# A change to a kernel

A Trainium2 kernel in raw Bass. Each change is traced through the code before it is run; then its result is given, and at the end why.

## The inputs

From the reference program:

~~~python
D_MODEL = 1024
BATCH = 1
SEQ = 512
DEPTH = 2
DEC_BATCH = 1
DEC_SEQ = 32
PAST_LEN = 128
CHUNK = 64
BAND_CHUNKS = 8
HEAD_DIM = 64
A_HEADS = 8
B_HEADS = 8
B_KEY_DIM = 64
B_VAL_DIM = 64
D_A = A_HEADS * HEAD_DIM
D_B = B_HEADS * B_KEY_DIM
AB_IN = 3 * D_A + 4 * D_B
REL_CLIP = 128
HGRN_BLOCK = 16
CONV_WIDTH = 3
N_GROUPS = 4
EXPERTS_PER_GROUP = 8
N_EXPERTS = N_GROUPS * EXPERTS_PER_GROUP
TOP_K_IN_GROUP = 2
D_EXPERT = 256
N_AB = (DEPTH + 1) // 2
N_C = DEPTH // 2
RMS_EPS = 1e-6
NEG_INF = -1e30
kernel_name = "chunk_band_hgrn2_shortconv_hmoe_step"
_drawn_inputs = setup_inputs
def setup_inputs(seed: int = 0) -> dict:
    key = jax.random.key(seed)
    ks = jax.random.split(key, 32)
    f32 = jnp.float32
    nrm = lambda k, shape, scale: jax.random.normal(k, shape, f32) * scale
    L_A = min(BAND_CHUNKS * CHUNK, PAST_LEN)
    return {
        "x_prompt": nrm(ks[0], (BATCH, SEQ, D_MODEL), 1.0),
        "x_sample": nrm(ks[1], (DEC_BATCH, DEC_SEQ, D_MODEL), 1.0),
        "cache_a_k": nrm(ks[2], (N_AB, DEC_BATCH, L_A, A_HEADS, HEAD_DIM), 1.0),
        "cache_a_v": nrm(ks[3], (N_AB, DEC_BATCH, L_A, A_HEADS, HEAD_DIM), 1.0),
        "state_hgrn": nrm(ks[4], (N_AB, DEC_BATCH, B_HEADS, B_KEY_DIM, B_VAL_DIM), 0.3),
        "state_conv": nrm(ks[5], (N_C, DEC_BATCH, CONV_WIDTH - 1, D_MODEL), 0.5),
        "norm_mix": 1.0 + nrm(ks[6], (DEPTH, D_MODEL), 0.01),
        "norm_ffn": 1.0 + nrm(ks[7], (DEPTH, D_MODEL), 0.01),
        "w_in_ab": nrm(ks[8], (N_AB, D_MODEL, AB_IN), D_MODEL ** -0.5),
        "w_out_ab": nrm(ks[9], (N_AB, D_A + D_B, D_MODEL), (D_A + D_B) ** -0.5),
        "q_norm": 1.0 + nrm(ks[10], (N_AB, HEAD_DIM), 0.01),
        "k_norm": 1.0 + nrm(ks[11], (N_AB, HEAD_DIM), 0.01),
        "rel_bias": nrm(ks[12], (N_AB, A_HEADS, 2 * REL_CLIP + 1), 0.1),
        "hgrn_lb_logits": nrm(ks[13], (N_AB + 1, D_B), 0.5),
        "hgrn_out_norm": 1.0 + nrm(ks[14], (N_AB, D_B), 0.01),
        "w_in_c": nrm(ks[15], (N_C, D_MODEL, 3 * D_MODEL), D_MODEL ** -0.5),
        "conv_w": nrm(ks[16], (N_C, CONV_WIDTH, D_MODEL), CONV_WIDTH ** -0.5),
        "w_out_c": nrm(ks[17], (N_C, D_MODEL, D_MODEL), D_MODEL ** -0.5),
        "w_group": nrm(ks[18], (DEPTH, D_MODEL, N_GROUPS), D_MODEL ** -0.5),
        "b_group": nrm(ks[19], (DEPTH, N_GROUPS), 0.01),
        "w_expert": nrm(ks[20], (DEPTH, D_MODEL, N_EXPERTS), D_MODEL ** -0.5),
        "b_expert": nrm(ks[21], (DEPTH, N_EXPERTS), 0.01),
        "w1": nrm(ks[22], (DEPTH, N_EXPERTS, D_MODEL, D_EXPERT), D_MODEL ** -0.5),
        "w3": nrm(ks[23], (DEPTH, N_EXPERTS, D_MODEL, D_EXPERT), D_MODEL ** -0.5),
        "w2": nrm(ks[24], (DEPTH, N_EXPERTS, D_EXPERT, D_MODEL), D_EXPERT ** -0.5),
    }
def setup_inputs(seed=0):
    import zlib
    import numpy as np
    out = dict(_drawn_inputs(seed))
    spreads = {}
    factors = {}
    for name, (base, spread) in spreads.items():
        noise = np.random.default_rng([zlib.crc32(name.encode()), seed]).standard_normal(out[name].shape)
        drawn = base * np.exp(spread * noise) if base else spread * noise
        out[name] = __import__('jax').numpy.asarray(drawn.astype(out[name].dtype))
    for name, factor in factors.items():
        out[name] = (out[name] * factor).astype(out[name].dtype)
    return out
~~~

## The kernel

This version passes the check below. Parts that the changes do not touch are left out, as marked.

~~~python
from contextlib import ExitStack
import numpy as np
import concourse.bass as bass
from concourse import mybir
F32 = mybir.dt.float32
F32R = mybir.dt.float32r
BF16 = mybir.dt.bfloat16
I32 = mybir.dt.int32
U32 = mybir.dt.uint32
ALU = mybir.AluOpType
ACT = mybir.ActivationFunctionType
AX = mybir.AxisListType
P = 128
D = 1024
KT = D // P
SEQ, DEC, PAST = 512, 32, 128
T = SEQ + DEC
NC = 5
ROWS = [128, 128, 128, 128, 32]
HALF = T // 2
NH, HD = 8, 64
DA = NH * HD
CH = 64
REL = 128
BLK = 16
# ... lines 26 to 35 left out
GROUPS = [4, 3, 5, 6, 0, 1, 2]
HG = DA // 2
# ... lines 38 to 48 left out
def hmoe_step(nc, x_prompt, x_sample, cache_a_k, cache_a_v, state_hgrn, state_conv, norm_mix, norm_ffn,
              w_in_ab, w_out_ab, q_norm, k_norm, rel_bias, hgrn_lb_logits, hgrn_out_norm, w_in_c, conv_w,
# ... lines 51 to 57 left out
    def sem(name):
        return ctx.enter_context(nc.semaphore(name))
    with ctx:
# ... lines 61 to 89 left out
        hss = small("hss", 2 * NH)
        hms = small("hms", 2 * NH)
        hrs = small("hrs", 2 * NH)
        rsum = small("rsum", NC * NH)
        rinv = small("rinv", 2 * NH)
        nmaxs = small("nmaxs", NC * NH)
        dec = small("dec", 2 * 4 * NPR)
        oss = small("oss", NH)
        oms = small("oms", NH)
        ors = small("ors", NH)
# ... lines 100 to 109 left out
        RING = 36
# ... lines 111 to 115 left out
        MISC = 169
        wab = [at(f"wab{s}", RING + 16 * s, [P, KT, HG]) for s in range(3)]
        wab_lo = [at(f"wab_lo{s}", RING + 16 * s, [P, KT, HG], F32R) for s in range(3)]
        wab_hi = [at(f"wab_hi{s}", RING + 16 * s + 8, [P, KT, HG], F32R) for s in range(3)]
        xc_hi = at("xc_hi", 152, [P, KT, T], F32R)
        xp_lo = at("xp_lo", MISC + 20, [P, KT, T], F32R)
        HI = RING + 48
# ... lines 123 to 125 left out
        rel = at("rel", HI + 11, [NH, 2 * REL + 1])
        rev = at("rev", HI + 12.5, [NH, 640])
# ... lines 128 to 137 left out
        bias = at("bias", RING + 32, [P, NH, 512])
# ... lines 139 to 154 left out
        qsq = [at(f"qsq{i}", 149 + i, [P, HG]) for i in range(2)]
# ... lines 156 to 204 left out
        cv = at("cv", 197, [P, T])
        hist = at("hist", 21.5, [P, KT, 2])
        tails = at("tails", 21.625, [P, 2, KT, 2])
        banks = ctx.enter_context(nc.psum_tensor("banks", [P, 8, 512], F32))
        bank = [banks[:, i, :] for i in range(8)]
        revs_dram = nc.dram_tensor("rev_bias_copies", [NH, 32, 640], F32, kind="Internal").ap()
        x_dram = [nc.dram_tensor(f"x_rows{i}", [T, D], F32, kind="Internal").ap() for i in range(2)]
        y_dram = [nc.dram_tensor(f"y_rows{i}", [2 * T * 2, 512], F32, kind="Internal").ap() for i in range(2)]
        tab_mm = sem("tab_mm"); rev_ok = sem("rev_ok")
        gmix_in = sem("gmix_in"); gffn_in = sem("gffn_in"); tab_in = sem("tab_in");
        pool_c = sem("pool_c"); const_ok = sem("const_ok")
        h_ok = sem("h_ok")
        sq_done = sem("sq_done"); rt_ok = sem("rt_ok")
        xn_ok = sem("xn_ok"); xt_mm = sem("xt_mm"); xt_a = sem("xt_a"); xt_d = sem("xt_d")
        dch = sem("dch"); ach = sem("ach")
        wab_in = [sem(f"wab_in{s}") for s in range(3)]
        w_hi = sem("w_hi"); w_lo = sem("w_lo")
        z_hi = sem("z_hi"); z_lo = sem("z_lo")
        z_mm = sem("z_mm"); z_free = [sem(f"z_free{b}") for b in range(4)]
        f_ok = sem("f_ok"); ln_ok = sem("ln_ok"); cum_ok = sem("cum_ok"); exp_ok = sem("exp_ok")
        hg_ok = sem("hg_ok")
        qsq_ok = sem("qsq_ok"); qms_ok = sem("qms_ok"); qrt_ok = sem("qrt_ok"); qk_ok = sem("qk_ok")
        v_ok = sem("v_ok"); out_dma = sem("out_dma"); sh_out = sem("sh_out"); qkT_mm = sem("qkT_mm"); qkT_ok = sem("qkT_ok")
        rb_dma = sem("rb_dma"); bias_in = sem("bias_in");
        cache_in = sem("cache_in"); kc_mm = sem("kc_mm"); kc_ok = sem("kc_ok"); st_in = sem("st_in")
        ko_mm = sem("ko_mm"); ko_ok = sem("ko_ok"); a_mm = sem("a_mm"); a_ok = sem("a_ok")
        u_mm = sem("u_mm"); st_ok = sem("st_ok"); o_mm = sem("o_mm"); osq_ok = sem("osq_ok"); hms_ok = sem("hms_ok")
        zt_ok = sem("zt_ok"); zt_mm = sem("zt_mm"); orms_ok = sem("orms_ok"); zB_ok = sem("zB_ok")
        s_mm = sem("s_mm"); s_ok = sem("s_ok"); p_ok = sem("p_ok"); pT_mm = sem("pT_mm")
        pT_a = sem("pT_a"); pT_d = sem("pT_d"); pv_mm = sem("pv_mm"); dg_ok = sem("dg_ok"); rb_mm = sem("rb_mm"); rb_ok = sem("rb_ok"); zn_ok = sem("zn_ok")
        zAh_ok = sem("zAh_ok"); zA_ok = sem("zA_ok")
        wo_in = [sem(f"wo_in{s}") for s in range(3)]
        op_mm = sem("op_mm"); op_add = sem("op_add")
        wr_in = sem("wr_in"); lg_mm = sem("lg_mm"); lg_ok = sem("lg_ok"); ge_ok = sem("ge_ok"); lgT_ok = sem("lgT_ok")
        ex_ok = sem("ex_ok")
        msk_ok = sem("msk_ok"); rk_mm = sem("rk_mm"); rk_ok = sem("rk_ok"); tb_mm = sem("tb_mm"); x_out = sem("x_out"); cm_mm = sem("cm_mm"); cnt_ok = sem("cnt_ok")
        w13_in = [sem(f"w13_in{s}") for s in range(6)]
        w2_in = [sem(f"w2_in{s}") for s in range(6)]
        sel_ok = sem("sel_ok"); xr_in = [sem(f"xr_in{i}") for i in range(2)]; g_mm = sem("g_mm"); xg_a = sem("xg_a"); xg_d = sem("xg_d")
        ix_ok = sem("ix_ok"); h_mm = sem("h_mm"); sg_ok = sem("sg_ok"); hh_ok = sem("hh_ok"); t_mm = sem("t_mm")
        ht_ok = sem("ht_ok"); y_mm = sem("y_mm"); ys_ok = sem("ys_ok"); scat = [sem(f"scat{j}") for j in range(4)]
        rows_in = [sem(f"rows_in{c}") for c in range(NC)]
        ov = [{n: sem(f"ov{l}_{n}") for n in ("free", "w", "sel", "xr", "mm", "act", "hid", "sc", "fd")}
              for l in range(2)]
        wc_in = [sem(f"wc_in{s}") for s in range(2)]
        wc_hi_ok = sem("wc_hi_ok"); wc_lo_ok = sem("wc_lo_ok")
        c_mm = sem("c_mm"); hc_ok = sem("hc_ok"); cg_ok = sem("cg_ok");
        lbm_ok = sem("lbm_ok"); lbe_ok = sem("lbe_ok")
# ... lines 253 to 261 left out
            return wo_in[(0, 1, 0, 2)[q]], 16 * ((2 * l + q // 2 + 1) if q % 2 == 0 else l + 1)
        def freed(unit, b):
            return len([u for u in range(unit + 1) if UNIT_BANK[u] == b])
        class Chain:
            def __init__(self, eng, done):
                self.eng, self.done, self.n = eng, done, 0
            def __call__(self, ins):
                self.n += 1
                ins.then_inc(self.done, 1)
                self.eng.wait_ge(self.done, self.n)
        def bc(ap, shape):
            return ap.to_broadcast(shape)
        zeroed = []
        @block.sync
        def _(sp):
            def x_load(c):
                src = x_prompt[0, c * P:(c + 1) * P, :] if c < 4 else x_sample[0, :, :]
                sp.dma_start(H[0:ROWS[c], c, :], src).then_inc(rows_in[c], 16)
            def group_load(n, parts=1):
                first = GROUPS[n // 2] * DA + (n % 2) * HG
                kt = KT // parts
                for i in range(parts):
                    sp.dma_start(wab[n % 3][:, i * kt:(i + 1) * kt, :],
                                 w_in_ab[0, i * kt * P:(i + 1) * kt * P, first:first + HG].rearrange("(k p) n -> p k n", p=P)).then_inc(wab_in[n % 3], 16)
            x_load(0)
            sp.dma_start(gmix[:], norm_mix[0:1, :].partition_broadcast(P)).then_inc(gmix_in, 16)
            group_load(0, 2)
            for c in range(1, NC):
                x_load(c)
            sp.dma_start(tab_rows[0:8, :], hgrn_lb_logits.rearrange("r (m p) -> (r m) p", p=P)).then_inc(tab_in, 16)
            sp.dma_start(tab_rows[8:12, :], hgrn_out_norm[0].rearrange("(m p) -> m p", p=P)).then_inc(tab_in, 16)
            sp.dma_start(tab_rows[12:12 + 3 * KT, :], conv_w[0].rearrange("j (k p) -> (j k) p", p=P)).then_inc(tab_in, 16)
            for i in range(2):
                sp.dma_start(tab_rows[12 + 3 * KT:13 + 3 * KT, i * HD:(i + 1) * HD], q_norm[0:1, :]).then_inc(tab_in, 16)
            group_load(1)
            sp.dma_start(rel[:], rel_bias[0]).then_inc(rb_dma, 16)
# ... lines 298 to 308 stand in the diff
            sp.wait_ge(st_ok, 4)
            sp.dma_start(nh_p[0, 0].rearrange("(a b) k v -> (b k) a v", b=2), st[NPR - 1][:]).then_inc(sh_out, 16)
            sp.wait_ge(st_ok, 5)
            sp.dma_start(nh_s[0, 0].rearrange("(a b) k v -> (b k) a v", b=2), st[NPR + 1][:]).then_inc(sh_out, 16)
            sp.dma_start(nk_s[0, 0, 0:PAST - DEC], cache_a_k[0, 0, DEC:]).then_inc(out_dma, 16)
            sp.dma_start(nv_s[0, 0, 0:PAST - DEC], cache_a_v[0, 0, DEC:]).then_inc(out_dma, 16)
            sp.wait_ge(qk_ok, 4 * NC)
            sp.dma_start(nk_p[0, 0].rearrange("(c p) h d -> p c (h d)", p=P), k_tok[:, 0:4, :]).then_inc(out_dma, 16)
            sp.dma_start(nk_s[0, 0, PAST - DEC:].rearrange("t h d -> t (h d)"), k_tok[0:DEC, 4, :]).then_inc(out_dma, 16)
            sp.wait_ge(rb_dma, 32)
            sp.wait_ge(z_mm, UNIT_END[11])
            for a in range(4):
                sp.dma_start(bias[32 * a:32 * a + 32, :, :],
                             bass.AP(revs_dram.tensor, P - 1 - 32 * a, [[639, 32], [32 * 640, NH], [1, 512]])).then_inc(bias_in, 16)
            sp.wait_ge(v_ok, 2 * NC)
            sp.dma_start(nv_p[0, 0].rearrange("(c p) h d -> p c (h d)", p=P), va[:, 0:4, :]).then_inc(out_dma, 16)
            sp.dma_start(nv_s[0, 0, PAST - DEC:].rearrange("t h d -> t (h d)"), va[0:DEC, 4, :]).then_inc(out_dma, 16)
            def out_load(l, q):
                w = (w_out_ab, w_out_c)[l]
                sp.dma_start(wo[l][q][:], w[0, :, q * OW:(q + 1) * OW].rearrange("(k p) n -> p k n", p=P)).then_inc(out_arrived(l, q)[0], 16)
# ... lines 329 to 354 left out
            def mixture(l):
# ... lines 356 to 391 left out
                for c in range(NC):
                    for i in range(2):
                        first = i * T + c * P
                        sp.dma_start(yab[c][0:ROWS[c], i, :], both[first:first + ROWS[c], :]).then_inc(rows_in[c], 16)
            sp.wait_ge(s_ok, NC * NH)
# ... lines 397 to 400 left out
            sp.wait_ge(out_dma, 16 * 6)
            sp.wait_ge(sh_out, 32)
# ... lines 403 to 432 left out
            with nc.allow_non_contiguous_dma(reason="two frames of each feature"):
                for j, dst in enumerate((nconv_p, nconv_s)):
                    for r in range(2):
                        sp.dma_start(dst[0, 0, r, :].rearrange("(k p) -> p k", p=P), tails[:, j, :, r]).then_inc(out_dma, 16)
# ... lines 437 to 439 left out
            for c in range(NC):
                sp.wait_ge(h_ok, 3 * NC + c + 1)
                dst = y_prompt[0, c * P:(c + 1) * P, :] if c < 4 else y_sample[0, :, :]
                sp.dma_start(dst, H[0:ROWS[c], c, :]).then_inc(out_dma, 16)
            sp.wait_ge(out_dma, 16 * (10 + NC))
        @block.gpsimd
        def _(pool):
# ... lines 447 to 481 left out
            def split(raw, hi, lo):
                for r, x, y in zip(raw, hi, lo):
                    last = pool.tensor_copy(x, r)
                last.then_inc(w_hi, 1)
                pool.wait_ge(w_hi, split.n + 1)
# ... lines 487 to 490 left out
            for n in range(14):
                pool.wait_ge(w_hi, n + 1)
                for k in range(0, KT, 2):
                    last = pool.tensor_tensor(wab_lo[n % 3][:, k:k + 2, :], wab[n % 3][:, k:k + 2, :],
                                              wab_hi[n % 3][:, k:k + 2, :].bitcast(F32), ALU.subtract)
# ... lines 496 to 538 left out
        def _(pe):
# ... lines 540 to 542 left out
            def norm_transpose(n, c):
                if n % 2 == 1 and c == 4:
                    idle_products(1, 6)
                pe.wait_ge(xn_ok, NC * n + c + 1)
                if n == 0 and c == 0:
                    pe.wait_ge(pool_c, zeroed[0])
                low = 6 if c % 2 == 0 else 4
                if n == 2:
                    low = CONV_BANKS[c]
                if n == 0 and c > 1:
                    pe.wait_ge(xt_d, NC * n + c - 1)
                if n == 2 and c > 2:
                    pe.wait_ge(xt_d, NC * n + c - 2)
                for half in range(2):
                    if n % 2 == 1 and c > 1:
                        pe.wait_ge(xt_a if half == 0 else xt_d, NC * n + c - 1)
                    for kk in range(4):
                        k = 4 * half + kk
                        last = pe.transpose(bank[low + half][:, kk * P:kk * P + ROWS[c]], (XN, XF)[n % 2][0:ROWS[c], c, k * P:(k + 1) * P],
                                            ident[0:ROWS[c], 0:ROWS[c]])
                    last.then_inc(xt_mm, 1)
            def norm_transposes(n):
                for c in range(NC):
                    norm_transpose(n, c)
            def unit(n, a):
                u_ = FIRST[n] + a
                b = UNIT_BANK[u_]
                if u_ >= 4:
                    pe.wait_ge(z_free[b], freed(u_, b) - 1)
                if u_ == SHARED.stop:
                    pe.wait_ge(st_ok, NC)
                    pe.wait_ge(zB_ok, NC)
                wh, wl = wab_hi[n % 3], wab_lo[n % 3]
                if 2 <= n < 8:
                    m, half = a // 2, a % 2
                    t = slice(half * HALF, (half + 1) * HALF)
                    out, cols = bank[b][:, 0:HALF], slice(m * P, (m + 1) * P)
                else:
                    t = slice(a * P, a * P + ROWS[a])
                    out = bank[b][0:ROWS[a], 0:HG]
                def term(w, x, k, **flags):
                    if 2 <= n < 8:
                        return pe.matmul(out, w[:, k, cols], x[:, k, t], **flags)
                    return pe.matmul(out, x[:, k, t], w[:, k, :], **flags)
                for k in range(KT):
                    term(wh, xc_hi, k, start=k == 0, stop=False)
                    last = term(wh, xp_lo, k, start=False, stop=False)
# ... lines 590 to 601 stand in the diff
                if c == 0:
                    pe.wait_ge(w_hi, 1)
                if c == NC - 1:
                    pe.wait_ge(tab_in, 16 * 5)
# ... lines 606 to 612 stand in the diff
                src = (q_tok, k_tok)[kind]
                pe.wait_ge(qk_ok, 2 * NC * kind + NC + c + 1)
                if i >= 2:
                    pe.wait_ge(qkT_ok, i - 1)
                else:
                    pe.wait_ge(zt_ok, NC)
                for m in range(4):
                    last = pe.transpose(bank[6 + i % 2][:, m * P:m * P + ROWS[c]], src[0:ROWS[c], c, m * P:(m + 1) * P],
                                        ident[0:ROWS[c], 0:ROWS[c]])
                last.then_inc(qkT_mm, 1)
            def hgrn_keys(c):
                if c == 0:
                    pe.wait_ge(hg_ok, 2)
                if c >= 2:
                    pe.wait_ge(ko_ok, c - 1)
                for m in range(4):
                    last = pe.transpose(bank[6 + c % 2][0:ROWS[c], m * P:(m + 1) * P], kinT[:, m, c * P:c * P + ROWS[c]], ident[:])
                last.then_inc(ko_mm, 1)
            def hgrn_products(c):
                if c < 2:
# ... lines 633 to 636 left out
                for m in range(4):
                    for r in range(ROWS[c] // PAIR):
                        t = slice(c * P + PAIR * r, c * P + PAIR * r + PAIR)
                        for par in range(2):
                            head = slice(64 * par, 64 * par + 64)
# ... lines 642 to 644 left out
            def hgrn_updates(c):
# ... lines 646 to 652 left out
                for m in range(4):
                    for r in range(ROWS[c] // PAIR):
                        rows = slice(PAIR * r, PAIR * r + PAIR)
                        for par in range(2):
                            cols = slice((2 * m + par) * HD, (2 * m + par + 1) * HD)
# ... lines 658 to 660 left out
            def hgrn_out(c):
# ... lines 662 to 668 left out
                for m in range(4):
                    out = [bank[6 + par][:, m * HD:(m + 1) * HD] for par in range(2)]
                    for r in range(n // PAIR):
                        rows = slice(PAIR * r, PAIR * r + PAIR)
# ... lines 673 to 676 left out
                    for r in range(n // PAIR):
                        for par in range(2):
                            head = slice(64 * par, 64 * par + 64)
# ... lines 680 to 710 left out
            NP = NC * NH // 2
# ... lines 712 to 716 left out
            def scores(j):
# ... lines 718 to 721 left out
                else:
                    pe.wait_ge(qkT_ok, 2 * NC)
# ... lines 724 to 727 left out
                heads = [slice(64 * par, 64 * par + 64) for par in range(2)]
# ... lines 729 to 783 left out
            def project_out(n, z, w, split_ok, splits):
                for i in range(OQ * NC):
# ... lines 786 to 797 left out
                    if s == OQ - 1 and c >= 2:
                        norm_transpose(2 * n + 1, c - 2)
# ... lines 800 to 804 left out
            def mixture(l):
                for c in (3, 4):
                    norm_transpose(2 * l + 1, c)
# ... lines 808 to 811 left out
                for k in range(KT):
                    for p0, t in ((0, slice(0, 2 * P)), (64, slice(2 * P, T))):
# ... lines 814 to 921 left out
            for c in range(3):
                norm_transpose(2, c)
            pe.wait_ge(wc_lo_ok, 1)
            frames_ready(3)
            for a in range(3):
                if a == 2:
                    norm_transpose(2, 3)
                    norm_transpose(2, 4)
# ... lines 930 to 944 left out
        @block.scalar
        def _(act):
            act.nop().then_inc(ys_ok, 2)
            def square(n, c):
                if n == 0:
                    act.wait_ge(rows_in[c], 16)
                    if c == NC - 1:
                        act.wait_ge(const_ok, 1)
                else:
                    act.wait_ge(h_ok, NC * (n - 1) + c + 1)
                act.activation(junk[:], H[:, c, :], ACT.Square, accum_out=ssq[:, c:c + 1]).then_inc(sq_done, 1)
                act.wait_ge(sq_done, NC * n + c + 1)
                act.activation(rms[:, c:c + 1], ssq[:, c:c + 1], ACT.Sqrt, bias=epsc[:, 0:1], scale=1.0 / D).then_inc(rt_ok, 1)
            def squares(n):
                for c in range(NC):
                    square(n, c)
            def xt_copy(n, c, half, done):
                act.wait_ge(xt_mm, NXT * n + 2 * c + half + 1)
                act.activation(XT[n // 2][:, 4 * half:4 * half + 4, c * P:c * P + ROWS[c]],
                               bank[6 - 2 * (c % 2) + half][:, :].rearrange("p (k t) -> p k t", k=4)[:, :, 0:ROWS[c]], ACT.Copy).then_inc(done, 1)
            def group_hi(n):
# ... lines 966 to 971 stand in the diff
                    for half in range(2):
                        act.wait_ge(xt_mm, NXT * n + 2 * c + half + 1)
                        last = act.activation(xc_hi[:, 4 * half:4 * half + 4, c * P:c * P + ROWS[c]],
                                              bank[low + half][:, :].rearrange("p (k t) -> p k t", k=4)[:, :, 0:ROWS[c]], ACT.Copy)
                    last.then_inc(xt_a, 1)
# ... lines 977 to 989 stand in the diff
                n = ROWS[c]
                act.wait_ge(ko_mm, c + 1)
                act.activation(kr[c][0:n, :], bank[6 + c % 2][0:n, :], ACT.Copy).then_inc(ko_ok, 1)
            def hgrn_square(c):
                n = ROWS[c]
                act.wait_ge(o_mm, c + 1)
                if c > 0:
                    act.wait_ge(hms_ok, c)
                act.activation(osq[0:n, :].rearrange("p (q n) -> p q n", q=2), banks[0:n, 6:8, 0:256], ACT.Square).then_inc(osq_ok, 1)
            def hgrn_root(c):
                n = ROWS[c]
                act.wait_ge(hms_ok, c + 1)
                if c > 0:
# ... lines 1003 to 1008 stand in the diff
                if n == 3:
                    act.wait_ge(cum_ok, 6)
                    act.activation(fT[:], cumT[:], ACT.Exp).then_inc(exp_ok, 1)
# ... lines 1012 to 1018 stand in the diff
                    act.wait_ge(z_mm, un + 1)
                    act.activation(dst[:, m, half * HALF:(half + 1) * HALF], bank[UNIT_BANK[un]][:, 0:HALF], fn).then_inc(z_free[UNIT_BANK[un]], 1)
                    if 1 <= un - SHARED.start <= NC:
                        hgrn_key_rows(un - SHARED.start - 1)
            for i in range(4 * NC):
                un = 34 + i
                n = ROWS[i % NC]
                if i % NC == 0:
                    group_hi(9 + i // NC)
                act.wait_ge(z_mm, un + 1)
                if i >= 4:
                    act.wait_ge(qms_ok, i - 3)
                b, c = UNIT_BANK[un], i % NC
                sl, heads = 4 * (i % 4), NH // 2
                if i == 2 * NC:
                    act.wait_ge(rb_dma, 32)
                    act.wait_ge(o_mm, 3)
                for h in range(heads):
                    last = act.activation(qsq[i % 2][0:n, h * HD:(h + 1) * HD], bank[b][0:n, h * HD:(h + 1) * HD], ACT.Square,
                                          accum_out=hss[0:n, sl + h:sl + h + 1])
                last.then_inc(qsq_ok, 1)
                lo = (i // NC % 2) * HG
                act.activation((q_tok if i < 2 * NC else k_tok)[0:n, c, lo:lo + HG], bank[b][0:n, 0:HG], ACT.Copy).then_inc(z_free[b], 1)
# ... lines 1042 to 1047 left out
            for i in range(2 * NC):
                un, (hh_, c) = 54 + i, divmod(i, NC)
                if c == 0:
                    group_hi(13 + hh_)
                act.wait_ge(z_mm, un + 1)
                act.activation(va[0:ROWS[c], c, hh_ * HG:(hh_ + 1) * HG], bank[UNIT_BANK[un]][0:ROWS[c], 0:HG], ACT.Copy).then_inc(z_free[UNIT_BANK[un]], 1)
                act.wait_ge(z_free[UNIT_BANK[un]], freed(un, UNIT_BANK[un]))
                act.nop().then_inc(v_ok, 1)
            NP = NC * NH // 2
            def soft(i):
                c, n = i // NH, ROWS[i // NH]
# ... lines 1059 to 1064 left out
            def prob_copy(j):
# ... lines 1066 to 1069 left out
                if c < 4:
                    act.activation(prT[0][:, 0:c + 1, :], bank[2][:, 0:P * (c + 1)].rearrange("p (k t) -> p k t", t=P), ACT.Copy).then_inc(pT_a, 1)
                else:
                    tie(act.activation(prT[0][:, 0, 0:DEC], bank[2][:, 0:DEC], ACT.Copy))
                    act.activation(prT[0][0:DEC, 1, 0:DEC], bank[2][0:DEC, P:P + DEC], ACT.Copy).then_inc(pT_a, 1)
            tie = Chain(act, ach)
            for t in range(NP + 4):
                if t >= 6 and (t - 6) % 4 == 0:
# ... lines 1078 to 1081 left out
                    act.activation(rb[:, :, 0:ROWS[c]], bank[6][:, :].rearrange("p (m t) -> p m t", m=4)[:, :, 0:ROWS[c]],
                                   ACT.Copy).then_inc(rb_ok, 1)
                if t >= 7 and (t - 7) % 4 == 0:
                    c = (t - 7) // 4
                    act.wait_ge(zn_ok, c + 1)
                    act.activation(zA_hi[:, :, c * P:c * P + ROWS[c]], zA[:, :, 0:ROWS[c]], ACT.Copy).then_inc(zAh_ok, 1)
# ... lines 1088 to 1093 left out
                if t == 1:
                    act.wait_ge(zB_ok, NC)
                    act.activation(zB_hi[:], zB[:], ACT.Copy).then_inc(z_hi, 1)
                if t == 9:
                    act.wait_ge(kc_mm, 1)
                    act.activation(kcT[:], bank[7][:, :].rearrange("p (m t) -> p m t", m=4), ACT.Copy).then_inc(kc_ok, 1)
            def out_hi(l, q):
                act.wait_ge(*out_arrived(l, q))
                act.activation(wo_hi[l][q][:], wo[l][q][:], ACT.Copy).then_inc(w_hi, 1)
            def mixture(l):
# ... lines 1104 to 1107 left out
                for c in range(NC):
                    square(2 * l + 1, c)
# ... lines 1110 to 1116 left out
                act.activation(lgT[0:NR, 0:2 * P], bank[0][0:NR, 0:2 * P], ACT.Copy).then_inc(lgT_ok, 1)
# ... lines 1118 to 1122 left out
                def xg_low(i):
                    return act.activation(xgT[i][:, 0:4, :].rearrange("p k s -> p (k s)"), bank[0][:, :], ACT.Copy)
                act.wait_ge(g_mm, 2 * PAIRS * l + 1)
                xg_low(0).then_inc(xg_a, 1)
                for u_ in range(PAIRS):
# ... lines 1128 to 1134 left out
                    for ab, e in enumerate(pair):
# ... lines 1136 to 1138 left out
                        act.activation(ys[e % 4][:], bank[6 + ab][:, :], ACT.Copy).then_inc(ys_ok, 1)
# ... lines 1140 to 1142 left out
                with act.If(most > CAP), act.Fori(0, ROUNDS - 1) as r:
                    with act.If(most > CAP * r + CAP):
                        with act.Fori(0, NE) as e:
# ... lines 1146 to 1149 left out
                            act.activation(ys[0][:], bank[6][:, :], ACT.Copy).then_inc(o["act"], 1)
            mixture(0)
            def conv_hi(m):
                act.wait_ge(wc_in[m % 2], 48 * (m // 2 + 1))
                act.activation(wc_hi[m % 2][:], wc[m % 2][:], ACT.Copy).then_inc(wc_hi_ok, 1)
# ... lines 1155 to 1158 left out
            for c in range(3):
                square(2, c)
            mixer_in_hi(2, range(3))
            for c in (3, 4):
                square(2, c)
            mixer_in_hi(2, (3, 4))
            for m in range(KT):
                for half in range(2):
                    act.wait_ge(c_mm, 2 * m + half + 1)
                    act.activation(hc[half][:], bank[3 * half + 2][:, 0:HALF], ACT.Copy).then_inc(hc_ok, 1)
                    act.wait_ge(cg_ok, 2 * m + half + 3)
                    act.activation(g_hi[m // 4][:, m % 4, half * HALF:(half + 1) * HALF], gst[:, half, :], ACT.Copy).then_inc(z_hi, 1)
# ... lines 1171 to 1176 left out
        def _(dve):
# ... lines 1178 to 1182 left out
            def norm(n, c):
                gain = gmix if n % 2 == 0 else gffn
                dve.wait_ge(rt_ok, NC * n + c + 1)
                tie(dve.reciprocal(rstd[:, c:c + 1], rms[:, c:c + 1]))
                if c == 0:
                    dve.wait_ge(gmix_in if n % 2 == 0 else gffn_in, 16 * (n // 2 + 1 + n % 2))
                x, h, g = (XN, XF)[n % 2][:, c, :], H[:, c, :], gain[:]
                if n % 2 == 1:
                    x, h, g = x.rearrange("p (k q) -> p q k", k=KT), by_rows(h), by_rows(g)
                dve.scalar_tensor_tensor(x, h, rstd[:, c:c + 1], g, ALU.mult, ALU.mult).then_inc(xn_ok, 1)
            def xt_high(n, c):
                dve.wait_ge(xt_mm, NXT * n + 2 * c + 2)
                dve.tensor_copy(XT[n // 2][:, 4:8, c * P:c * P + ROWS[c]],
                                bank[7 - 2 * (c % 2)][:, :].rearrange("p (k t) -> p k t", k=4)[:, :, 0:ROWS[c]]).then_inc(xt_d, 1)
            def mixer_in_lo(n, lo, chunks=range(NC)):
                for c in chunks:
                    low, t = 6 - 2 * (c % 2) if n == 0 else CONV_BANKS[c], slice(c * P, c * P + ROWS[c])
                    dve.wait_ge(xt_a, NC * n + c + 1)
                    for half in range(2):
                        last = dve.tensor_tensor(lo[:, 4 * half:4 * half + 4, t],
                                                 bank[low + half][:, :].rearrange("p (k t) -> p k t", k=4)[:, :, 0:ROWS[c]],
                                                 xc_hi[:, 4 * half:4 * half + 4, t].bitcast(F32), ALU.subtract)
                    last.then_inc(xt_d, 1)
            def vb_copy(hh_, c):
                un = FIRST[hh_] + c
# ... lines 1208 to 1218 stand in the diff
            tie(dve.tensor_copy(tabs[:], bank[4][:, 0:13 + 3 * KT]))
            vb_copy(0, 3)
            vb_copy(0, 4)
            dve.wait_ge(rb_dma, 16)
            dve.tensor_copy(rev[:, 384:639], rel[:, 2 * REL - 1:0:-1])
            dve.tensor_copy(rev[:, 0:384], bc(rel[:, 2 * REL:2 * REL + 1], [NH, 384])).then_inc(rev_ok, 1)
            tie(dve.tensor_tensor(lb[:], lbl[:, 0:4], lbl[:, 4:8], ALU.max))
            dve.tensor_tensor(lbe[:].rearrange("p (r m) -> p r m", r=2), lbl.rearrange("p (r m) -> p r m", r=2),
                              bc(lb[:].unsqueeze(1), [P, 2, 4]), ALU.subtract).then_inc(lbm_ok, 1)
            for c in range(NC):
                vb_copy(1, c)
            dve.wait_ge(lbe_ok, 1)
            tie(dve.tensor_tensor(lbs[:], lbe[:, 0:4], lbe[:, 4:8], ALU.add))
            tie(dve.reciprocal(lbs[:], lbs[:]))
            tie(dve.tensor_tensor(lb[:], lbe[:, 0:4], lbs[:], ALU.mult))
            tie(dve.tensor_scalar(lbs[:], lb[:], -1.0, 1.0, ALU.mult, ALU.add))
            dve.wait_ge(gffn_in, 16 * 2)
            tie(dve.tensor_scalar(qgain[:], tabs[:, 12 + 3 * KT:13 + 3 * KT], HD ** -0.5, None, ALU.mult))
            dve.wait_ge(const_ok, 1)
# ... lines 1238 to 1261 left out
            first = cumT[:].rearrange("p m (g b t) -> p (m g) b t", b=2, t=BLK)[:, :, 0, :]
            dve.tensor_tensor(first, first, bc(within.unsqueeze(2), [P, 4 * NPR, BLK]), ALU.subtract).then_inc(cum_ok, 1)
# ... lines 1264 to 1269 left out
            def hgrn_mask(c):
                n = ROWS[c]
                dve.wait_ge(a_mm, c + 1)
                for par in range(2):
                    last = dve.copy_predicated(am[c][0:n, par, :, :],
                                               bc(tri_mask[0:n, :].bitcast(U32).unsqueeze(1), [n, 4, PAIR]),
                                               bank[2 + 2 * (c % 2) + par][0:n, 0:4 * PAIR].rearrange("p (m t) -> p m t", m=4))
                last.then_inc(a_ok, 1)
            def hgrn_sums(c):
                n = ROWS[c]
                dve.wait_ge(osq_ok, c + 1)
                dve.tensor_reduce(oss[0:n, :], osq[0:n, :].rearrange("p (h v) -> p h v", h=NH), AX.X, ALU.add).then_inc(hms_ok, 1)
            def hgrn_norm(c):
# ... lines 1283 to 1287 left out
                dve.tensor_tensor(ot[0:n, :].rearrange("p (m q v) -> p q m v", m=4, q=2),
                                  banks[0:n, 6:8, 0:256].rearrange("p q (m v) -> p q m v", m=4),
                                  bc(ors[0:n, :].rearrange("p (q m) -> p q m", q=2).unsqueeze(3), [n, 2, 4, HD]), ALU.mult).then_inc(zt_ok, 1)
            def hgrn_gate(c):
                n = ROWS[c]
                t = slice(c * P, c * P + n)
# ... lines 1294 to 1296 left out
            def hgrn_chain(c, half):
                groups = range(ROWS[c] // PAIR)[2 * half:2 * half + 2]
                dve.wait_ge(u_mm, c + 1)
                if c == 4 and half == 0:
                    dve.wait_ge(st_in, 16)
                    t = dec[:, 4 * NPR:8 * NPR].rearrange("p (m g) -> p m g", m=4)[:, :, NPR - 1:NPR]
                    tie(dve.tensor_tensor(st[NPR][:], st[NPR][:], bc(t, [P, 4, HD]), ALU.mult))
                for r in groups:
# ... lines 1305 to 1310 left out
                    tie(dve.tensor_tensor(st[state_of(g) + 1][:], upd, bc(t, [P, 4, HD]), ALU.mult))
# ... lines 1312 to 1316 left out
            dve.wait_ge(rb_dma, 32)
# ... lines 1318 to 1326 left out
            for i in range(4 * NC):
                un, c, n = 34 + i, i % NC, ROWS[i % NC]
                sl = slice(4 * (i % 4), 4 * (i % 4) + NH // 2)
                four = [n, NH // 2, HD]
                lo = (i // NC % 2) * HG
                d = (q_tok if i < 2 * NC else k_tok)[0:n, c, lo:lo + HG].rearrange("p (h d) -> p h d", d=HD)
# ... lines 1333 to 1337 left out
                scaled = dve.tensor_tensor(d, d, bc(hrs[0:n, sl].unsqueeze(2), four), ALU.mult)
                if i < 2 * NC:
                    scaled.then_inc(qk_ok, 1)
                else:
                    tie(scaled)
                    dve.tensor_tensor(d, d, bc(kgain[0:n, :].unsqueeze(1), four), ALU.mult).then_inc(qk_ok, 1)
# ... lines 1344 to 1354 left out
            def rows_T(i):
# ... lines 1356 to 1358 left out
                dve.wait_ge(qkT_mm, i + 1)
                if kind:
                    dve.tensor_copy(dst, src).then_inc(qkT_ok, 1)
                else:
                    dve.tensor_scalar(dst, src, qgain[:, 0:1], None, ALU.mult).then_inc(qkT_ok, 1)
# ... lines 1364 to 1367 left out
            NP = NC * NH // 2
            def score_max(i):
                c, h = divmod(i, NH)
# ... lines 1371 to 1388 left out
            def sums_diagonal(c):
                n = ROWS[c]
                sl = slice((c % 2) * NH, (c % 2 + 1) * NH)
                dve.wait_ge(p_ok, NH * (c + 1))
                tie(dve.reciprocal(rinv[0:n, sl], rsum[0:n, c * NH:(c + 1) * NH]))
                if c > 0:
                    dve.wait_ge(rb_mm, c)
                dve.tensor_tensor(dg[0:n, :, :, 0:n], bc(ident[0:n, 0:n].unsqueeze(1).unsqueeze(1), [n, 2, 4, n]),
                                  bc(rinv[0:n, sl].rearrange("p (m q) -> p q m", q=2).unsqueeze(3), [n, 2, 4, n]), ALU.mult).then_inc(dg_ok, 1)
# ... lines 1398 to 1408 left out
            for t in range(NP + 4):
# ... lines 1410 to 1416 left out
                if t == 3:
                    dve.wait_ge(z_hi, 1)
                    dve.wait_ge(sh_out, 32)
# ... lines 1420 to 1424 left out
            def out_lo(l, q):
                dve.wait_ge(w_hi, 15 + OQ * l + q)
                dve.tensor_tensor(wo_lo[l][q][:], wo[l][q][:], wo_hi[l][q][:].bitcast(F32), ALU.subtract).then_inc(w_lo, 1)
            def residual(n):
                for i in range(OQ * NC):
# ... lines 1430 to 1435 left out
                    if s == OQ - 1:
                        dve.wait_ge(op_add, OQ * NC * n + i + 1)
                        dve.nop().then_inc(h_ok, 1)
                        if c > 0:
                            norm(2 * n + 1, c - 1)
                norm(2 * n + 1, NC - 1)
                xt_high(2 * n + 1, NC - 1)
            residual(0)
            def route(l):
# ... lines 1445 to 1451 left out
                for i in range(2):
                    c2 = slice(2 * i, 2 * i + 2)
                    tie(dve.tensor_tensor(lg[:, c2, :], z[i][:, c2, :], bc(biasr[:].unsqueeze(1), [P, 2, NR]), ALU.add))
                dve.tensor_tensor(lg[0:DEC, 4, :], z[1][0:DEC, 4, :], biasr[0:DEC, :], ALU.add).then_inc(lg_ok, 1)
                dve.wait_ge(lg_ok, l + 1)
                def first_max(v, w, rev, eq, key, hot, top):
                    tie(dve.tensor_reduce(top, v, AX.X, ALU.max))
                    tie(dve.tensor_tensor(eq, v, bc(top.unsqueeze(2), [P, NC, w]), ALU.is_equal))
                    tie(dve.tensor_tensor(key, eq, bc(rev.unsqueeze(1), [P, NC, w]), ALU.mult))
                    tie(dve.tensor_reduce(c1[1][:], key, AX.X, ALU.max))
                    tie(dve.tensor_tensor(hot, key, bc(c1[1][:].unsqueeze(2), [P, NC, w]), ALU.is_equal))
                hot_g, hot1, hot2 = rt[2][:, :, 0:4], rt[2][:, :, 4:12], rt[2][:, :, 12:20]
                first_max(lgg, NG, rev4[:], rt[0][:, :, 0:4], rt[1][:, :, 0:4], hot_g, c1[0][:])
                dve.tensor_tensor(rt[3][:, :, 0:NG], lgg, bc(c1[0][:].unsqueeze(2), [P, NC, NG]), ALU.subtract).then_inc(ge_ok, 1)
                four = [P, NC, NG, EPG]
                r4 = [t[:].rearrange("p c (g j) -> p c g j", g=NG) for t in rt]
                tie(dve.tensor_tensor(r4[0], lge, bc(hot_g.unsqueeze(3), four), ALU.mult))
# ... lines 1469 to 1475 left out
                tie(dve.tensor_tensor(hot_g, hot_g, bc(frame_ok[:].unsqueeze(2), [P, NC, NG]), ALU.mult))
                for i, hot in enumerate((hot1, hot2)):
                    tie(dve.tensor_tensor(m12[:, i, :, :].rearrange("p c (g j) -> p c g j", g=NG), bc(hot_g.unsqueeze(3), four),
                                          bc(hot.unsqueeze(2), four), ALU.mult))
# ... lines 1480 to 1482 left out
                tie(dve.tensor_tensor(row_of[:, :, :, 0:NE], m12[:], bc(r2.unsqueeze(3), both), ALU.mult))
                tie(dve.tensor_tensor(row_of[:, :, :, NE:2 * NE], m12[:], bc(r2[:, 0, :].unsqueeze(1).unsqueeze(3), both), ALU.mult))
# ... lines 1485 to 1487 left out
                tie(dve.tensor_tensor(earlier[:], bc(bank[1][:, 0:NC * NE].rearrange("p (c n) -> p c n", c=NC).unsqueeze(1), both), m12[:], ALU.mult))
# ... lines 1489 to 1493 left out
                for ab in range(2):
                    half = slice(64 * ab, 64 * ab + 64)
# ... lines 1496 to 1510 left out
            def hot_slots(i):
                full = [P, NC, 2 * CAP]
                return dve.tensor_tensor(hot_slot[:, NC * i:NC * i + NC, :], bc(rank[:, NC * i:NC * i + NC].unsqueeze(2), full),
                                         bc(slot_no[:].unsqueeze(1), full), ALU.is_equal)
            def row_numbers():
                return dve.scalar_tensor_tensor(yidx[:], found[:, 0:NE], 2.0 * LOW, found[:, 3 * NE:4 * NE], ALU.mult, ALU.add)
            def mixture(l):
# ... lines 1518 to 1569 left out
                if l == 0:
                    conv_lo(0)
                    for chunks in (range(3), range(3, NC)):
                        for c in chunks:
                            combine(l, c)
                            if c > chunks[0]:
                                norm(2, c - 1)
                        norm(2, chunks[-1])
                        mixer_in_lo(2, xc_lo, chunks)
# ... lines 1579 to 1594 left out
            def conv_g_lo(m, half):
                t = slice(half * HALF, (half + 1) * HALF)
# ... lines 1597 to 1603 left out
            parts = [[(0, HALF, 0)], [(0, SEQ - HALF, HALF), (SEQ - HALF, HALF, SEQ)]]
            for m in range(KT):
                tie(dve.tensor_copy(u[:, S0:S0 + 2], hist[:, m, :]))
                for half in range(2):
                    dve.wait_ge(hc_ok, 2 * m + half + 1)
                    for a, b, t0 in parts[half]:
                        col = t0 + 2 + (2 if t0 == SEQ else 0)
                        tie(dve.tensor_tensor(u[:, col:col + b - a], bank[3 * half + 1][:, a:b], hc[half][:, a:b], ALU.mult))
                    for a, b, t0 in parts[half]:
# ... lines 1613 to 1627 left out
_INS = ['x_prompt', 'x_sample', 'cache_a_k', 'cache_a_v', 'state_hgrn', 'state_conv', 'norm_mix', 'norm_ffn', 'w_in_ab',
        'w_out_ab', 'q_norm', 'k_norm', 'rel_bias', 'hgrn_lb_logits', 'hgrn_out_norm', 'w_in_c', 'conv_w', 'w_out_c',
        'w_group', 'b_group', 'w_expert', 'b_expert', 'w1', 'w3', 'w2']
_OUTS = [(1, SEQ, D), (1, DEC, D), (1, 1, SEQ, NH, HD), (1, 1, SEQ, NH, HD), (1, 1, PAST, NH, HD), (1, 1, PAST, NH, HD),
         (1, 1, NH, HD, HD), (1, 1, NH, HD, HD), (1, 1, 2, D), (1, 1, 2, D)]
# ... lines 1633 to 1648 left out
~~~

## The check

Each version is built for the chip and then run in the instruction-level simulator with its race detector on. The run must end, and the outputs must be finite and agree with the reference within bounds. A version can fail by a data race, a semaphore race, a deadlock, NaN or inf, wrong values, a read of memory that it has not written, or a refusal by the build. The simulator fills memory that was never written with NaN and refuses most reads of bytes that still belong to an earlier tile.

## Change 1, to the kernel above

~~~diff
--- before.py
+++ after.py
@@ -298,11 +298,12 @@
             group_load(2)
             sp.dma_start(kgain[:], k_norm[0:1, :].partition_broadcast(P)).then_inc(gffn_in, 16)
             sp.dma_start(gffn[:], norm_ffn[0:1, :].partition_broadcast(P)).then_inc(gffn_in, 16)
-            sp.wait_ge(rev_ok, 1)
-            sp.dma_start(revs_dram[:, :, 0:639], bc(rev[:, 0:639].unsqueeze(1), [NH, 32, 639])).then_inc(rb_dma, 16)
             for n in range(3, 14):
                 sp.wait_ge(z_mm, UNIT_END[n - 3])
                 group_load(n)
+                if n == 3:
+                    sp.wait_ge(rev_ok, 1)
+                    sp.dma_start(revs_dram[:, :, 0:639], bc(rev[:, 0:639].unsqueeze(1), [NH, 32, 639])).then_inc(rb_dma, 16)
                 if n == 9:
                     sp.wait_ge(hg_ok, 2)
                     sp.dma_start(st[NPR][:], state_hgrn[0, 0].rearrange("(a b) k v -> (b k) a v", b=2)).then_inc(st_in, 16)
@@ -590,12 +591,13 @@
                     if u_ > 0:
                         last = term(wl, xc_hi, k, start=False, stop=k == KT - 1)
                 if u_ == 0:
+                    norm_transpose(0, 1)
+                    norm_transpose(0, 2)
                     pe.wait_ge(w_lo, 1)
                     for k in range(KT):
                         last = term(wl, xc_hi, k, start=False, stop=k == KT - 1)
                 last.then_inc(z_mm, 1)
             norm_transpose(0, 0)
-            norm_transpose(0, 1)
             for c in range(NC):
                 pe.wait_ge(xt_a, c + 1)
                 pe.wait_ge(xt_d, c + 1)
@@ -606,7 +608,7 @@
                     rows = 13 + 3 * KT
                     pe.transpose(bank[4][:, 0:rows], tab_rows[:, :], ident[0:rows, 0:rows]).then_inc(tab_mm, 1)
                 unit(0, c)
-                if c + 2 < NC:
+                if 1 <= c and c + 2 < NC:
                     norm_transpose(0, c + 2)
             def rows_T(i):
                 kind, c = divmod(i, NC)
@@ -966,6 +968,10 @@
                 if n < 14:
                     act.wait_ge(wab_in[n % 3], 16 * (n // 3 + 1 + (n % 3 == 0)))
                     act.activation(wab_hi[n % 3][:], wab[n % 3][:], ACT.Copy).then_inc(w_hi, 1)
+            def first_hi(half):
+                k = slice(half * KT // 2, (half + 1) * KT // 2)
+                act.wait_ge(wab_in[0], 16 * (half + 1))
+                return act.activation(wab_hi[0][:, k, :], wab[0][:, k, :], ACT.Copy)
             def mixer_in_hi(n, chunks=range(NC)):
                 for c in chunks:
                     low = 6 - 2 * (c % 2) if n == 0 else CONV_BANKS[c]
@@ -977,13 +983,18 @@
             act.wait_ge(pool_c, zeroed[0])
             act.activation(warm[:], epsc[:], ACT.Sqrt)
             square(0, 0)
-            group_hi(0)
-            for c in range(1, NC):
+            first_hi(0)
+            mixer_in_hi(0, [0])
+            first_hi(1).then_inc(w_hi, 1)
+            square(0, 1)
+            for c in range(2, NC):
                 square(0, c)
                 mixer_in_hi(0, [c - 1])
+                if c == 3:
+                    group_hi(1)
             mixer_in_hi(0, [NC - 1])
-            group_hi(1)
             group_hi(2)
+            group_hi(3)
             act.wait_ge(lbm_ok, 1)
             act.activation(lbe[:], lbe[:], ACT.Exp).then_inc(lbe_ok, 1)
             def hgrn_key_rows(c):
@@ -1003,6 +1014,8 @@
                     act.wait_ge(zt_ok, c)
                 act.activation(oms[0:n, :], oss[0:n, :], ACT.Sqrt, bias=epsc[0:n, 0:1], scale=1.0 / HD).then_inc(orms_ok, 1)
             for n in range(6):
+                if n > 0:
+                    group_hi(n + 3)
                 if n == 2:
                     act.wait_ge(f_ok, 5)
                     act.activation(fT[:], fT[:], ACT.Ln).then_inc(ln_ok, 1)
@@ -1012,7 +1025,6 @@
                     act.activation(cumT[:], cumT[:], ACT.Exp, scale=-1.0).then_inc(exp_ok, 1)
                     act.activation(dec[:], dec[:], ACT.Exp).then_inc(exp_ok, 1)
                 dst, fn = ((fT, ACT.Sigmoid), (qdecT, ACT.Silu), (gateT, ACT.Silu))[n // 2]
-                group_hi(n + 3)
                 for b in range(4):
                     un = FIRST[n + 2] + b
                     m, half = 2 * (n % 2) + b // 2, b % 2
@@ -1208,11 +1220,12 @@
                 dve.wait_ge(z_mm, un + 1)
                 dve.tensor_copy(vb[0:ROWS[c], c, hh_ * HG:(hh_ + 1) * HG], bank[un % 4][0:ROWS[c], 0:HG]).then_inc(z_free[un % 4], 1)
             norm(0, 0)
+            mixer_in_lo(0, xp_lo, [0])
             norm(0, 1)
-            for c in range(NC):
+            for c in range(1, NC):
+                if c + 1 < NC:
+                    norm(0, c + 1)
                 mixer_in_lo(0, xp_lo, [c])
-                if c + 2 < NC:
-                    norm(0, c + 2)
                 if c >= 2:
                     vb_copy(0, c - 2)
             dve.wait_ge(tab_mm, 1)
~~~

### Trace

1. The hunks in order:
   - SP: the `revs_dram` store and its `rev_ok` wait move from before `group_load(3)` to just after it (`rev`, `rb_dma`).
   - PE, `unit`: chunks 1 and 2 are transposed inside unit 0, between the `wh` terms and the `w_lo` wait (banks 4 to 7, `xt_mm`).
   - PE, startup: `norm_transpose(0, 1)` is dropped, and the loop transposes `c + 2` only for `1 <= c`.
   - ACT: new `first_hi(half)` reads half of `wab[0]` and writes half of `wab_hi[0]` behind `wab_in[0]`.
   - ACT, startup: reordered to `first_hi(0)`, chunk 0 split, `first_hi(1)`, squares; `group_hi(1)` runs at c=3; `group_hi(3)` comes before the `lbe` exponential.
   - ACT, gate loop: `group_hi(n + 3)` moves to the head of each trip and is skipped for n=0.
   - DVE: `mixer_in_lo(0, xp_lo, [0])` precedes `norm(0, 1)`, and the loop starts at 1 with the norm before the low part.

2. SP store. Could the moved `rev_ok` wait stall the ring? `group_load(3)` needs `z_mm >= UNIT_END[0]`, units 0 to 4. DVE raises `rev_ok` after `vb_copy(0, 4)` (`z_mm` 5) and `rb_dma` 16, and `rel` was requested earlier on SP. Neither depends on group 4. The second `rb_dma` increment is still issued only after `rev_ok`, which follows DVE's wait for 16, so the thresholds 16 and 32 each have one meaning. The bias load, ACT at `i == 2 * NC` and DVE still wait for 32. Closed by `sp.wait_ge(rb_dma, 32)` for the DRAM read-back.

3. PE bank reuse. Chunk 0 uses banks 6 and 7, chunk 1 uses 4 and 5, chunk 2 uses 6 and 7. Unit 0 is accumulating in its own bank; `vb_copy` reads `bank[un % 4]`, so that is bank 0. The Trainium skill's PSUM page limits the clearing of written bits to the bank written, so a transpose in 4 to 7 does not disturb bank 0's open sum. Chunk 2 waits `xt_d >= NC*0 + 2 - 1 = 1`; DVE raises that after reading both halves, itself behind `xt_a >= 1`. Chunk 3, issued at c=1, waits `xt_d >= 2`; chunk 4, at c=2, waits `xt_d >= 3`. At c=4 the table transpose takes bank 4 after `xt_d >= 5`. No bank is reused early.

4. Does the startup cycle close on itself?
   - ACT `square(0, 0)` gives `rt_ok` 1; DVE `norm(0, 0)` gives `xn_ok` 1; PE transposes chunk 0, `xt_mm` 2.
   - ACT splits chunk 0 (`xt_a` 1), then `first_hi(1)` gives `w_hi` 1, then `square(0, 1)` gives `rt_ok` 2.
   - DVE does the low part of chunk 0 (`xt_d` 1), `norm(0, 1)` (`xn_ok` 2), then at c=1 `norm(0, 2)`, needing `rt_ok` 3.
   - ACT's trip c=2 does `square(0, 2)` before `mixer_in_hi(0, [1])`, so `rt_ok` 3 comes without chunk 1.
   - PE in unit 0 needs `xn_ok` 2 and 3 with `xt_d` 1; all arrive. `w_lo` 1 needs only Pool behind `w_hi` 1.
   - Middle trip, ACT c=3: `square(0, 3)`, `mixer_in_hi(0, [2])` with `xt_mm` 6, already issued before PE's `w_lo` wait; then `group_hi(1)`, whose load has no wait before it.
   - Chunk 3 needs `xn_ok` 4 from DVE's c=2 trip. Chunk 4 needs `xn_ok` 5 from the c=3 trip. DVE's c=4 trip skips the norm.
   - Unit 4 needs `z_free[0]` 1, from `vb_copy(0, 0)` in DVE's c=2 trip.
   No cycle.

5. `group_hi(3)` before the `lbe` exponential. It waits `wab_in[0] >= 16 * (1 + 1 + 1) = 48`: 32 from group 0's two parts and 16 from group 3. SP issues group 3 after `z_mm` 5, and PE reaches that without `lbe_ok`. DVE waits for `lbe_ok` only after `vb_copy(1, c)`, and ACT raises it after `lbm_ok`, which DVE gives earlier. The overwrite of `wab_hi[0]` is behind PE's last read of group 0 through `z_mm`, the load and `wab_in[0]`. Groups 4 to 8 then come from n=1 to 5, and group 9 from the next loop, so each group is split once and in order. `w_hi` count n+1 still means group n for Pool.

6. Coverage of `first_hi(0)` by `w_hi`. It has no increment; `first_hi(1).then_inc(w_hi, 1)` follows it on the same engine. The PSUM page makes ScalarE's queue strict FIFO and engine-attached updates fire on completion, so Pool's and PE's reads behind `w_hi` 1 follow both halves. The k ranges are 0:4 and 4:8, 4 KiB each of the 8 KiB buffer, and cover all of `wab_hi[0]`.

7. Does `first_hi(0)`'s own wait prove that k 0:4 of `wab[0]` landed? `group_load(0, 2)` sets `kt = 4` and issues two transfers back to back:
   `sp.dma_start(wab[n % 3][:, i * kt:(i + 1) * kt, :], ...).then_inc(wab_in[n % 3], 16)`.
   Both raise `wab_in[0]`, and nothing stands between them. The passing kernel waited `16 * (0 + 1 + True) = 32`, the full sum. The new line is `act.wait_ge(wab_in[0], 16 * (half + 1))`, which is 16 for half 0.

8. Could 16 be reached otherwise than by part 0? The DMA page says each transfer's 16 comes as increments from up to 16 engines that finish independently, that completion is not FIFO per issuing engine, and that two in-flight DMAs sharing one semaphore can fill each other's count. Part 0 may have given 12 and part 1 the other 4, or part 1 may supply all 16. `first_hi(0)` would then read rows of `wab[0]` still being written. Same issuing queue is not a substitute. Nothing else orders it: `pool_c`, `rows_in[0]` and `sq_done` say nothing about weights. The suspicion stays open and is a fault. `first_hi(1)` at 32 is sound.

9. Is this pattern already present elsewhere with its intermediate count waited for? `tab_in` is waited at 80 for five loads; `gffn_in` at 32 for `kgain` and `gffn`; `rows_in` is one semaphore per chunk; `rb_dma` 16 has its second load gated by `rev_ok`; group 3's 48 is gated by `z_mm`. The printed waits use full sums, so this intermediate threshold is new.

10. Remaining memory. `xc_hi` covers 152 to 169 and `xp_lo` 189 to 206; both were already written while later chunks were squared and normed. The earlier `group_hi(1)` writes `wab_hi[1]` at 60 to 68 before `square(0, 4)`; the placement of `junk` is left out, so an overlap there cannot be judged.

11. Weighing. Bank order, startup order, ring counts and the `rev` move all close. The one fault is the wait for 16 on `wab_in[0]` while two transfers that both raise it are in flight: increments of either can meet it. It is met at ACT's first weight copy and exists on every schedule as an ambiguous wait, whereas bad bytes would appear only on some timings. The unordered read of `wab[0]` is its consequence, so a semaphore race is the expected first report, with a data race next. A pass would need the check to treat same-queue transfers as completing in order.

Verdict before the run: it fails with a semaphore race (chance of passing: 13 in 100).

### Result

The version failed with a semaphore race.

~~~text
SemaphoreRace: Activation (I-9279) waits for semaphore $116 wab_in0 >= 16, which can be met by SP (I-283) (incremented it to 16) and also by SP (I-284) (incremented it to 32): on hardware the wait may pass after either.
~~~

## Trying a fix

Steps 7 and 8 found this fault: the Activation wait in `first_hi(0)` for `wab_in0 >= 16` can be met by I-283 or I-284, the two transfers of `group_load(0, 2)`. The SP queue must hold part 1 until part 0's 16 has arrived. This needs no further semaphore.

~~~diff
--- before.py
+++ after.py
@@ -282,4 +282,6 @@
                 kt = KT // parts
                 for i in range(parts):
+                    if i > 0:
+                        sp.wait_ge(wab_in[n % 3], 16 * i)
                     sp.dma_start(wab[n % 3][:, i * kt:(i + 1) * kt, :],
                                  w_in_ab[0, i * kt * P:(i + 1) * kt * P, first:first + HG].rearrange("(k p) n -> p k n", p=P)).then_inc(wab_in[n % 3], 16)
~~~

Part 1 is now issued only after SP has seen part 0's full 16, so its increments are ordered after those that `first_hi(0)` counts. Only group 0 has two parts, so the totals 32 and 48 stay. SP waits only on its own earlier transfer, which closes no cycle, though later loads are issued later. The remaining risk is a fault hidden until now, such as an overlap of the left-out `junk` with the earlier `group_hi(1)`. Chance of passing: 80 in 100.

The patched version passed the check.

The run confirms that the SP wait closes the reported race and shows no second fault; the patched version was not run on a chip. It cures the fault but adds more order than needed: the transfers of `group_load(0, 2)` can no longer overlap, and the later SP loads wait too. "The SP queue must hold part 1" is too strong: part 0 could instead raise its own semaphore, awaited in `first_hi(0)`, with the later `wab_in[0]` thresholds recounted.

## Why change 1 failed

The deciding rule comes from the message and the Trainium skill's DMA page: a wait for one transfer must not be met by another in-flight transfer's increments. An increment that the wait does not count is safe when it is ordered after the wait, or after the increments that the wait counted.

The same two loads stand in the passing kernel. There `group_hi(0)` waited for the full sum before reading anything, so no partial count was ever awaited.

A chip could be harmed: the page reports stale partitions when two in-flight DMAs share a semaphore. In the failing version `first_hi(0)` could likewise copy weights that have not landed (not run).

The trace in hindsight. The forecast was right, and steps 7 and 8 decided it. The result settles the doubt left open in step 8. The patched version passed with the reordered startup kept, which supports the closures in steps 2 to 6. Step 10 could not judge `junk`, whose placement is left out; the patched version passed with that order unchanged. The data race that step 11 ranks next was not reported. No second fault was named.

To carry over. When a wait for all parts of a split load becomes one wait per part, check that each part in flight raises its own semaphore, with later thresholds on the old one recomputed, or that the next part is issued only after the earlier part's full count.
